# A change to a kernel

A Trainium2 kernel in Tile. Each change is traced through the code before it is run; then its result is given, and at the end why.

## The inputs

From the reference program:

~~~python
D_MODEL = 1024
BATCH = 1
SEQ = 512
DEPTH = 1
D_MIX = D_MODEL
N_MIXERS = 4
GROUP_W = D_MIX // N_MIXERS
HEAD_DIM = 64
N_HEADS_G = GROUP_W // HEAD_DIM
SSD_STATE = 128
SSD_CONV = 4
SSD_CHUNK = 128
RWKV_DECAY_LORA = 32
RWKV_A_LORA = 32
RWKV_GATE_LORA = 64
RWKV_GN_EPS = 64e-5
GLA_DK = GROUP_W // 2
GLA_HEAD_K = GLA_DK // N_HEADS_G
GLA_GATE_LORA = 16
GLA_GATE_TAU = 16.0
GLA_CHUNK = 64
MLSTM_CONV = 4
MLSTM_CHUNK = 64
N_EXPERTS = 32
TOP_K = 4
D_EXPERT = D_MODEL
SWIGLU_LIMIT = 7.0
SWIGLU_ALPHA = 1.702
EXPERT_BLOCK = 128
PLE_DIM = 256
DEEPNORM_ALPHA = (2 * DEPTH) ** 0.25
DEEPNORM_BETA = (8 * DEPTH) ** -0.25
LN_EPS = 1e-5
NORM_EPS = 1e-5
SSD_SPLITS = (GROUP_W, GROUP_W, SSD_STATE, SSD_STATE, N_HEADS_G)
RWKV_SPLITS = (GROUP_W, GROUP_W, GROUP_W, RWKV_DECAY_LORA, RWKV_A_LORA, RWKV_GATE_LORA)
GLA_SPLITS = (GLA_DK, GLA_DK, GROUP_W, GLA_GATE_LORA, GROUP_W)
MLSTM_SPLITS = (GROUP_W, GROUP_W, GROUP_W, N_HEADS_G, N_HEADS_G, GROUP_W)
~~~

The reference program's inputs, by name, type and shape:

~~~text
x: float32 [1, 512, 1024]
p: float32 [1, 1, 512, 256]
w_in: float32 [1, 1024, 3484]
w_out: float32 [1, 1024, 1024]
ln1_g: float32 [1, 1024]
ln1_b: float32 [1, 1024]
ssd_conv_w: float32 [1, 4, 512]
ssd_conv_b: float32 [1, 512]
ssd_a_log: float32 [1, 4]
ssd_dt_bias: float32 [1, 4]
ssd_d: float32 [1, 4]
ssd_norm_g: float32 [1, 256]
rwkv_mu: float32 [1, 896]
rwkv_w0: float32 [1, 256]
rwkv_w_up: float32 [1, 32, 256]
rwkv_a0: float32 [1, 256]
rwkv_a_up: float32 [1, 32, 256]
rwkv_g_up: float32 [1, 64, 256]
rwkv_k_k: float32 [1, 256]
rwkv_k_a: float32 [1, 256]
rwkv_r_k: float32 [1, 4, 64]
rwkv_ln_g: float32 [1, 256]
rwkv_ln_b: float32 [1, 256]
gla_gate_up: float32 [1, 16, 128]
gla_gate_b: float32 [1, 128]
gla_norm_g: float32 [1, 256]
mlstm_conv_w: float32 [1, 4, 512]
mlstm_conv_b: float32 [1, 512]
mlstm_i_b: float32 [1, 4]
mlstm_f_b: float32 [1, 4]
mlstm_norm_g: float32 [1, 256]
router_w: float32 [1, 1024, 32]
router_b: float32 [1, 32]
exp_w_gu: float32 [1, 32, 1024, 2048]
exp_b_gu: float32 [1, 32, 2048]
exp_w_down: float32 [1, 32, 1024, 1024]
exp_b_down: float32 [1, 32, 1024]
ple_gate_w: float32 [1, 1024, 1024]
ple_proj: float32 [1, 256, 1024]
ln2_g: float32 [1, 1024]
ln2_b: float32 [1, 1024]
~~~

## The kernel

This version passes the check below. Parts that the changes do not touch are left out, as marked.

~~~python
import math
from contextlib import ExitStack
import concourse.bass as bass
import concourse.tile as tile
from concourse import mybir
from concourse._compat import with_exitstack
F32 = mybir.dt.float32
F32R = mybir.dt.float32r
BF = mybir.dt.bfloat16
I32 = mybir.dt.int32
U32 = mybir.dt.uint32
AF = mybir.ActivationFunctionType
ALU = mybir.AluOpType
PSUM = bass.MemoryType.PSUM
DRAM = bass.MemoryType.DRAM
ALPHA = 2.0 ** 0.25
T = 512
D = 1024
E = 32
NT = 4
KT = 8
C0 = math.exp(-0.5)
SLOTS = {"rb": 14, "xh": 8, "wr": 2, "wh": 2, "wl": 2, "zb": 4, "zc": 7, "yy": 2, "rc": 4, "rd": 6, "mc": 5, "md": 4}
BANKS = {"r": 2, "o": 1, "p": 2, "m": 3}
RING2 = 8
RING3, XG, AB = 8, 2, 2
CAP = 96
NS = CAP // 32
OPT = {"conv": ("sx0",), "lnt": ("vv","va","aa","va"), "lov": ("zb",), "pl": (0,5,8,13,16,21), "pt": (), "em": 20, "wk": 6, "ml": 0, "hold": 0, "gm": (0,), "pe": 0, "order": "SABZDIgvLqmoM", "wm": (10,8,0), "bn": (), "ad": (), "rb": (2,0,3), "pf": {(0,1):15}, "ex": 4, "xq": 1, "aq": 1,  "ap": 2, "t1": (8,8), "pa": 1,  "op": ((2,1),(0,))}
EMPTY = 4096.0
BLOCKS = ["lora", "rk0", "rk1", "rr0", "rr1", "rv0", "rv1", "small", "sx0", "sx1", "sB", "sC",
          "mq0", "mq1", "mk0", "mk1", "gq", "gk"]
BI = {n: i for i, n in enumerate(BLOCKS)}
GROUPS = ["sz", "go", "mv", "gv", "mo"]
GI = {n: i for i, n in enumerate(GROUPS)}
PV = {}
def _pv(name, n):
    PV[name] = (sum(w for _, w in PV.values()), n)
# ... lines 39 to 41 left out
NPV = sum(w for _, w in PV.values())
@with_exitstack
def tile_hybrid_trunk(ctx: ExitStack, tc: tile.TileContext, A, out, dbg=None):
    nc = tc.nc
    v, s, g, pe, sy = nc.vector, nc.scalar, nc.gpsimd, nc.tensor, nc.sync
    const = ctx.enter_context(tc.tile_pool(name="const", bufs=1))
    dram = ctx.enter_context(tc.tile_pool(name="dram", bufs=1, space=DRAM))
    ident = const.tile([128, 128], F32, name="ident")
# ... lines 50 to 52 left out
    ones = const.tile([128, 128], F32, name="ones")
    v.memset(ones, 1.0)
    tri = const.tile([128, 128], F32, name="tri")
    g.affine_select(out=tri, in_=ones, compare_op=ALU.is_ge, fill=0.0, base=0,
                    pattern=[[1, 128]], channel_multiplier=-1)
    x1d = dram.tile([T, D], F32, name="x1d")
    accd = dram.tile([T, D], F32, name="accd")
    ovt = dram.tile([128, E + 2], F32, name="ovt")
    ove = dram.tile([128, 1], I32, name="ove")
    R = {
        "rankm": const.tile([128, NT, E], F32, name="rankm"),
        "aux": const.tile([128, NT, E, 5], BF, name="aux"),
        "cnt": const.tile([128, E], F32, name="cnt"),
        "biasd": dram.tile([96, 3 * D], BF, name="biasd"),
        "sel": const.tile([96, E], BF, name="sel"),
        "iota": const.tile([128, 128], BF, name="iota"), "iota3": const.tile([128, NS, 4, 32], BF, name="iota3"),
        "row": const.tile([128, 1], F32, name="row"), "auxi": const.tile([128, NT, 2], BF, name="auxi"), "mx": const.tile([128, NT, 8], F32, name="mx"), "oh": const.tile([128, NT, 4, E], BF, name="oh"),
    }
    rbp = ctx.enter_context(tc.tile_pool(name="rbp", bufs=1, side="right"))
# ... lines 72 to 76 left out
def _rsqrt(nc, pool, y, x, scale, eps, name):
    v = nc.vector
    z, a = pool.tile(y.shape, F32, name=name + "z"), pool.tile(y.shape, F32, name=name + "a")
# ... lines 80 to 84 left out
        for _ in range(3):
# ... lines 86 to 91 left out
    for _ in range(3):
# ... lines 93 to 95 left out
def mixers(tc, nc, A, rbp, dram, mix, ctx, ident, ones, tri, x1d, accd, R, dbg):
    v, s, g, pe, sy = nc.vector, nc.scalar, nc.gpsimd, nc.tensor, nc.sync
    mp = mix.enter_context(tc.tile_pool(name="mp", bufs=1))
    wk = mix.enter_context(tc.tile_pool(name="wk", bufs=1))
    wq = mix.enter_context(tc.tile_pool(name="wq", bufs=1))
    early = ExitStack()
    wrp = ctx.enter_context(tc.tile_pool(name="wrp", bufs=1, side="right"))
    wz = early.enter_context(tc.tile_pool(name="wz", bufs=1, side="right"))
    pg = mix.enter_context(tc.tile_pool(name="pg", bufs=1, space=PSUM))
    def tl(tag, shape, name, dtype=F32):
        return {"rb": rbp, "zb": wz, "zc": wz, "rd": wz, "wr": wrp, "yy": wq, "rc": wq, "mc": wq}.get(tag, wk).tile(shape, dtype, name=name, tag=tag, bufs=SLOTS[tag])
    def ps(tag, name):
        return pg.tile([128, 512], F32, name=name, tag=tag, bufs=BANKS[tag])
    def mm(o, l, r, start=True, stop=True, **kw):
        pe.matmul(o, l, r, start=start, stop=stop, **kw)
    def flat(t):
        return t.rearrange("p a b -> p (a b)")
    W2 = [128, 2, 512]
    def split(src, shape, name, hi="wh", lo="wl", raw="wr"):
        w = tl(raw, shape, name)
        sy.dma_start(w, src)
        wh, wl = tl(hi, shape, name + "h", F32R), tl(lo, shape, name + "l", F32R)
        s.activation(wh, w, AF.Copy)
        (v if (raw if raw == "zb" else name[:2]) in OPT["lov"] else g).tensor_sub(wl, w, wh.bitcast(F32))
        return wh, wl
    def wsplit(i):
        return split(A["wA"][i], [128, KT, 128], "w")
    def warm(n):
        p = ps("m", "warm")
        for _ in range(n):
            mm(p, wt[:, 0:128], wt)
    wt = mp.tile([128, 512], BF, name="wt")
# ... lines 128 to 132 left out
    pv = mp.tile([128, NPV], F32, name="pv")
    tv = mp.tile([128, 16], F32, name="tv")
    up = mp.tile([128, 256], F32, name="up")
    gup = mp.tile([128, 128], F32, name="gup")
    gv = mp.tile([128, 4, 256], F32, name="gv")
# ... lines 138 to 141 left out
    def P(name, i=0, t=pv):
        o, n = PV[name]
        assert i < n
        return t[:, o + i:o + i + 1]
    omu = mp.tile([128, 7], F32, name="omu")
    v.tensor_scalar(omu, pv[:, 0:7], -1.0, 1.0, op0=ALU.mult, op1=ALU.add)
    pvh = mp.tile([128, NPV], F32, name="pvh")
    v.tensor_scalar(pvh, pv, 0.5, None, op0=ALU.mult)
    H = lambda name, i=0: P(name, i, pvh)
    kb = mp.tile([128, 2], F32, name="kb")
# ... lines 152 to 160 left out
    m64 = mp.tile([128, 2, 64], F32, name="m64")
# ... lines 162 to 167 left out
    mbd = mp.tile([128, 128], F32, name="mbd")
    g.tensor_copy(mbd, tri)
    g.memset(mbd[0:64, 64:128], 0.0)
    idb, neg = mp.tile([128, 128], BF, name="idb"), mp.tile([128, 128], BF, name="neg")
    v.tensor_copy(idb, ident)
    v.tensor_scalar(neg, tri, -1.0, 1e9, op0=ALU.add, op1=ALU.mult)
    def masked4(p):
        mm(p, idb, neg[:, None].to_broadcast([128, 4, 128]), start=False, stop=True, skip_group_check=True)
    def proj(name):
        i = BI[name]
        wh, wl = w0 if i == 0 else wsplit(i)
        p = ps("p", "pj")
        n = 0
        for a, b in ((wh, xh), (wl, xh), (wh, xl)):
            for k in range(KT):
                if i == 0 and n in (2, 4, 6):
                    warm(OPT["wm"][1])
                mm(p, a[:, k], b[k // 2][:, k % 2], start=(n == 0), stop=(n == 3 * KT - 1))
                n += 1
        return p
    def projt(name):
        i = GI[name]
        w = [split(A["wT"][i, h], [128, 4, 256], "w") for h in range(2)]
        for c in range(NT):
            tk = slice(128 * c, 128 * c + 128)
            p = ps("p", "pt")
            n = 0
            for a, b in ((0, xh), (1, xh), (0, xl)):
                for k in range(KT):
                    mm(p[:, 0:256], b[k // 2][:, k % 2, tk], w[k // 4][a][:, k % 4], start=(n == 0), stop=(n == 3 * KT - 1))
                    n += 1
            yield p[:, 0:256]
    Y = {}
    def finish_tm(name, k, i, y, tag, pt="m"):
        if k // 2 not in Y:
            Y[k // 2] = (tl(tag, W2, name + "h", F32R), tl(tag, W2, name + "l", F32R))
# ... lines 204 to 211 left out
        if dbg is not None and name in dbg:
            sy.dma_start(dbg[name][128 * i:128 * i + 128], y)
    def rsqrt(y, x, scale, eps, name):
        _rsqrt(nc, mp, y, x, scale, eps, name)
    def shift_mix(p, i, dst):
        s.activation(dst, p, AF.Copy, scale=omu[:, i:i + 1])
        v.scalar_tensor_tensor(dst[:, 1:], p[:, :511], P("mu", i), dst[:, 1:], op0=ALU.mult, op1=ALU.add)
    HP = [(j, p, slice(64 * p, 64 * p + 64)) for j in range(2) for p in range(2)]
    def rwkv():
        lo = tl("rc", [128, 512], "lo")
# ... lines 222 to 247 left out
        ep, em, eex = tl("rb", W2, "ep"), tl("rb", W2, "em"), sgw
        s.activation(ep, cs, AF.Exp, scale=-C0 / 2)
        s.activation(em, cs, AF.Exp, scale=C0 / 2)
# ... lines 251 to 265 left out
        AR = [tl("rb", [128, 8, 2, 64], f"AR{j}") for j in range(2)]
        KB = [tl("rb", [128, 8, 2, 64], f"KB{j}") for j in range(2)]
# ... lines 268 to 272 left out
        pend = mp.tile([128, 2, 8, 1], F32, name="pend")
# ... lines 274 to 277 left out
        G = [tl("rb", [128, 2, 4, 2, 64], f"G{i}") for i in range(NT)]
        gd = dram.tile([2, NT, 2, 4, 32, 32], F32, name="gd")
# ... lines 280 to 319 left out
        td = [dram.tile([2, 2, 32, 512], F32, name=f"td{n}") for n in range(2)]
        for t_, src in zip(td, (Tx, Tn)):
            sy.dma_start(t_.rearrange("q d b n -> (q d b) n"), flat(src))
        AQ = tl("rb", [128, 32, 32], "AQ")
# ... lines 324 to 343 left out
        SS = mp.tile([128, 2, 2, 2, 64], F32, name="SS", tag="SS")
        g.memset(SS, 0.0)
        SP = mp.tile([128, 2, 64], F32, name="SP")
        def turned(c):
            tk = slice(64 * c, 64 * c + 64)
            KT_, VU = tl("rd", [128, 256], "KT"), tl("rd", [128, 4, 64], "VU")
            p_ = ps("o", "kT")
            for j in range(2):
                pe.transpose(p_[:, 128 * j:128 * j + 128], KB[j][:, c].rearrange("p a b -> p (a b)"), ident)
                pe.transpose(p_[0:64, 256 + 128 * j:384 + 128 * j], rv_[:, j, tk], ident)
            s.activation(KT_, p_[:, 0:256], AF.Copy)
            s.activation(VU[0:64].rearrange("p a b -> p (a b)"), p_[0:64, 256:512], AF.Copy)
            return KT_, VU
        ahead = turned(0)
        for c in range(8):
            i, cc = c // 2, c % 2
            S0, S1 = SS[:, c % 2], SS[:, (c + 1) % 2]
            KT_, VU = ahead
            if c < 7:
                ahead = turned(c + 1)
            W = tl("rd", [128, 4, 64], "W")
# ... lines 365 to 397 left out
            mu = mp.tile([128, 3, 4], F32, name=f"rmu{i}")
# ... lines 399 to 437 left out
    Z = {}
    q8 = lambda n: mp.tile([128, NT, 8], F32, name=n)
    q4 = lambda n: mp.tile([128, NT, 4], F32, name=n)
    def bc4(ap):
        return ap[:, None].to_broadcast([128, NT, 4])
    def group(name, fn, tag="zb"):
        t_ = Z[name] = tl(tag, [128, NT, 256], "z_" + name)
        for i, p in enumerate(projt(name)):
            if fn == "value":
                s.activation(t_[:, i], p, AF.Copy)
            else:
                s.activation(t_[:, i], p, AF.Tanh, scale=0.5)
            if fn == "silu":
                v.scalar_tensor_tensor(t_[:, i], t_[:, i], 1.0, p, op0=ALU.add, op1=ALU.mult)
    def small():
# ... lines 453 to 491 left out
        Z["la"], Z["ge"], Z["eq"] = la, ge, eq
    def wide(src, name, tag="mc"):
        t = tl(tag, [128, NT, 4, 32], name)
        g.memset(t, 0.0)
        v.tensor_copy(t[:, :, :, 0], src)
        return t.rearrange("p i h c -> p i (h c)")
    def rows_of(src, name, pt, tag):
        w = wide(src, name + "w", tag)
        p = ps(pt, name)
        for c in range(NT):
            pe.transpose(p[:, 128 * c:128 * c + 128], w[:, c], ident)
        return p
    def cols_of(rows, name, pt):
        p = ps(pt, name)
        for c in range(NT):
            pe.transpose(p[:, 128 * c:128 * c + 128], rows[:, 128 * c:128 * c + 128], ident)
        return p.rearrange("p (i h c) -> p i h c", i=NT, h=4)[:, :, :, 0]
    h64_ = lambda t: t.rearrange("p (h d) -> p h d", d=64)
    def ssd():
        sp = Z["sp"]
        xs, Bf, Cf = Z["xs"], Z["Bf"], Z["Cf"]
        sA, adt = mp.tile([128, 4], F32, name="sA"), q4("adt")
# ... lines 514 to 518 left out
        ac = mp.tile([128, 2, NT, 4], F32, name="ac")
# ... lines 520 to 526 left out
        prev = mp.tile([128, 2, 4, 64], F32, name="prev")
        for c in range(NT):
# ... lines 529 to 572 left out
            sq, sr = tl("md", [128, 256], "sq"), mp.tile([128, 2], F32, name=f"srs{c}")
# ... lines 574 to 577 left out
    def mlstm():
# ... lines 579 to 589 left out
        for i in reversed(range(NT)):
# ... lines 591 to 622 left out
            rd = mp.tile([128, 5, 4], F32, name=f"rd{i}")
# ... lines 624 to 640 left out
    def gla():
# ... lines 642 to 663 left out
        for c in range(7):
            i, cp = c // 2, c % 2
            r = slice(64 * cp, 64 * cp + 64)
            for h in range(4):
                mm(pc[cp][32 * h:32 * h + 32, 64 * i:64 * i + 64], kdt[r, i, 32 * h:32 * h + 32],
# ... lines 669 to 673 left out
        for c in range(NT):
            tk = slice(128 * c, 128 * c + 128)
            p = ps("m", "ga")
            for i in range(2):
# ... lines 678 to 685 left out
            for cp in range(2):
                if c == 0 and cp == 0:
                    continue
                t64 = slice(128 * c + 64 * cp, 128 * c + 64 * cp + 64)
                for h in range(4):
                    mm(po[64 * cp:64 * cp + 64, 64 * h:64 * h + 64], qb[h // 2][:, h % 2, t64], gs[:, 2 * c + cp],
# ... lines 692 to 695 left out
            gr = mp.tile([128, 2, 4], F32, name=f"grs{c}")
# ... lines 697 to 702 left out
    def biases():
        it = tl("md", [128, 128], "it", I32)
        g.iota(it, pattern=[[1, 128]], base=1, channel_multiplier=0)
        v.tensor_copy(R["iota"], it)
        for c in range(4):
            v.tensor_copy(R["iota3"][:, :, c], R["iota"][:, 0:CAP].rearrange("p (s t) -> p s t", t=32))
        v.tensor_scalar(i32f, it[:, 0:E], -1.0, None, op0=ALU.add)
        g.iota(it[:, 0:1], pattern=[[1, 1]], base=0, channel_multiplier=1)
        v.tensor_copy(R["row"], it[:, 0:1])
        v.tensor_copy(trib, tri)
# ... lines 713 to 718 left out
        for c in range(6):
            cc = slice(512 * c, 512 * c + 512)
            b0, bb = tl("mc", [96, 512], "b0"), tl("md", [96, 512], "bb", BF)
            for q in range(3):
                sy.dma_start(b0[32 * q:32 * q + 32], A["bias"][:, cc])
            s.activation(bb, b0, AF.Copy)
            for n in (64, 32):
                g.tensor_sub(b0[0:n], b0[0:n], bb[0:n])
                s.activation(bb[0:n], b0[0:n], AF.Copy)
            sy.dma_start(R["biasd"][:, cc], bb)
    late = dbg is None or "x1" in dbg or "acc" in dbg
    xt, L = [], {}
    def residual():
# ... lines 732 to 737 left out
        L["rb"] = mp.tile([128, E], F32, name="rb")
        sy.dma_start(L["rb"], A["rb"].to_broadcast([128, E]))
        lnT = mp.tile([128, 2, KT], F32, name="lnT")
        sy.dma_start(lnT, A["lnT"])
# ... lines 742 to 748 left out
        L["rs"] = mp.tile([128, E], F32, name="rsum")
        v.tensor_add(L["rb"], L["rb"], p[:, 0:E])
        s.activation(L["rs"], p[:, E:2 * E], AF.Copy)
        for i in range(NT):
            xt.append(tl("xh", [128, D], f"xt{i}"))
            sy.dma_start(xt[i], A["xt"][:, i])
            s.activation(xt[i], xt[i], AF.Copy, scale=ALPHA)
    def mixed(p, i, kq, w, first, last):
        tk = slice(128 * i, 128 * i + 128)
        for kk in range(2):
            for y, u in ((0, 0), (1, 0), (0, 1)):
                mm(p, Y[kq][y][:, kk, tk], w[u][:, kk], start=(first and kk + y + u == 0), stop=(last and kk + u == 2))
    def added(p, i, h, total=None):
        hs = slice(512 * h, 512 * h + 512)
        if total is None:
            v.tensor_add(xt[i][:, hs], xt[i][:, hs], p)
        else:
            v.scalar_tensor_tensor(xt[i][:, hs], p, 1.0, xt[i][:, hs], op0=ALU.mult, op1=ALU.add, accum_out=total)
    def wout(h, kq, *tags):
        return split(A["wO"][h, kq], [128, 2, 512], "wo", *tags)
    seq = ["rb"] * 7 + ["r2"] * RING2 + ["rb"] * (SLOTS["rb"] - 9) + ["wr"] * 2 + ["r3"] * RING3 + ["rb"] * 2
    room = {**SLOTS, "r2": RING2, "r3": RING3, "pp": NT}
    def raw(look=False):
        n = R["n"]
        if n < len(seq) + OPT["ex"]:
            tag = (seq[:-2] + ["pp"] * OPT["ex"] + seq[-2:])[n]
        else:
            tag = seq[(n - OPT["ex"]) % len(seq)]
        if look:
            return tag, R["at"].get(tag, 0) % room[tag]
        R["n"] += 1
        R["at"][tag] = R["at"].get(tag, 0) + 1
        return R["pools"][tag].tile([128, D], F32, name="w", tag=tag, bufs=room[tag])
    def ahead(n):
        for _ in range(n):
            R["taken"].append(raw(look=True))
            w = raw()
            sy.dma_start(w, A["we"][0, len(R["pre"])])
            R["pre"].append(w)
    R["pre"], R["raw"], R["n"], R["at"], R["taken"] = [], raw, 0, {}, []
    R["peek"] = lambda: raw(look=True)
    def outproj():
        for h in range(2):
            banks = {}
            for n, kqs in enumerate(((2, 1), (0,))):
                w = [wout(h, kq) for kq in kqs]
                ahead(OPT["pf"].get((n, h), 0))
                for i in reversed(range(NT)):
                    if n == 0:
                        banks[i] = ps("pr"[i % 2], "mix")
                    for kq, u in zip(kqs, w):
                        mixed(banks[i], i, kq, u, kq == 2, kq == 0 and not (h == 1 and OPT["hold"]))
                    if n == 1 and not (h == 1 and OPT["hold"]):
                        added(banks[i], i, h)
        return banks
    mx = R["mx"]
    mi = mp.tile([128, NT, 8], U32, name="mi")
    st = mp.tile([128, NT, 2], F32, name="st")
    ag = mp.tile([128, NT, 2], F32, name="ag")
    rs = mp.tile([128, NT, 2], F32, name="rs")
    mskb = mp.tile([128, NT, E], BF, name="mskb")
    i32f = mp.tile([128, E], F32, name="i32f")
    trib, onb = mp.tile([128, 128], BF, name="trib"), mp.tile([128, 128], BF, name="onb")
    def norm1(i):
        for h in range(2):
            if h == 1 and OPT["hold"]:
                p = banks[i]
                mixed(p, i, 3, w3[h], False, True)
            else:
                p = ps("m" if OPT["hold"] else "pr"[(i + h) % 2], "mix")
                mixed(p, i, 3, w3[h], True, True)
            added(p, i, h, st[:, i, h:h + 1])
        v.tensor_scalar(ag[:, i, 0:1], st[:, i, 0:1], st[:, i, 1:2], -1.0 / D, op0=ALU.add, op1=ALU.mult)
        s.activation(mp.tile([128, D], BF, name="dev", tag="SS"), xt[i], AF.Square, bias=ag[:, i, 0:1], accum_out=ag[:, i, 1:2])
        rsqrt(rs[:, i, 0:1], ag[:, i, 1:2], 1.0 / D, 1e-5, f"ln{i}")
    def apply1(i):
        for h in range(2):
            y, hs = xt[i][:, 512 * h:512 * h + 512], slice(512 * h, 512 * h + 512)
            ln = OPT["lnt"][i][h]
            if ln == "v":
                v.scalar_tensor_tensor(y, y, ag[:, i, 0:1], L["ln1_g"][:, hs], op0=ALU.add, op1=ALU.mult)
                v.scalar_tensor_tensor(y, y, rs[:, i, 0:1], L["ln1_b"][:, hs], op0=ALU.mult, op1=ALU.add)
            else:
                if ln == "a":
                    v.tensor_mul(rs[:, i, 1:2], ag[:, i, 0:1], rs[:, i, 0:1])
                    s.activation(y, y, AF.Identity, scale=rs[:, i, 0:1], bias=rs[:, i, 1:2])
                else:
                    g.tensor_scalar(y, y, ag[:, i, 0:1], rs[:, i, 0:1], op0=ALU.add, op1=ALU.mult)
                g.tensor_mul(y, y, L["ln1_g"][:, hs])
                g.tensor_add(y, y, L["ln1_b"][:, hs])
        L["x", i] = (s if OPT["xq"] else sy).dma_start(x1d[128 * i:128 * i + 128], xt[i]).ins
        if i and OPT["aq"] == 0:
            (s if OPT["xq"] else sy).dma_start(accd[128 * i:128 * i + 128], xt[i])
        if dbg is not None and "acc" not in dbg:
            sy.dma_start(dbg["x1"][128 * i:128 * i + 128], xt[i])
    def router(i):
        lgt, oh = L["lgt"], R["oh"]
        xT = tl("xh", [128, KT, 128], "xT")
        for h in range(2):
            p = ps("m", "x1T")
            for k in range(4):
                pe.transpose(p[:, 128 * k:128 * k + 128], xt[i][:, 512 * h + 128 * k:512 * h + 128 * k + 128], ident)
            s.activation(flat(xT[:, 4 * h:4 * h + 4]), p, AF.Copy)
        p = ps("m", "lg")
        for k in range(KT):
            mm(p[:, 0:E], xT[:, k], L["rwg"][:, k], start=(k == 0), stop=(k == KT - 1))
        v.scalar_tensor_tensor(lgt[:, i], L["rs"], ag[:, i, 0:1], p[:, 0:E], op0=ALU.mult, op1=ALU.add)
        v.scalar_tensor_tensor(lgt[:, i], lgt[:, i], rs[:, i, 0:1], L["rb"], op0=ALU.mult, op1=ALU.add)
        v.max(mx[:, i], lgt[:, i])
        v.max_index(mi[:, i], mx[:, i], lgt[:, i])
        v.tensor_tensor(oh[:, i], i32f[:, None].to_broadcast([128, 4, E]),
                        mi[:, i, 0:4, None].to_broadcast([128, 4, E]), op=ALU.is_equal)
        with nc.allow_low_precision(reason="sums of one 1 and three 0"):
            v.tensor_reduce(mskb[:, i], oh[:, i].rearrange("p a e -> p e a"), axis=mybir.AxisListType.X, op=ALU.add)
    rwkv()
    v.tensor_scalar(gv[:, 1:4], gv[:, 1:4], 0.5, None, op0=ALU.mult)
    def xs():
        Z["xs"] = [conv(f"sx{j}", "scw", "scb", j) for j in range(2)]
    def bc():
        Z["Bf"] = conv("sB", "scw", "scb", 2)
        Z["Cf"] = conv("sC", "scw", "scb", 3)
    def go():
        group("go", "silu")
        for i in range(NT):
            g.tensor_mul(Z["go"][:, i], Z["go"][:, i], gv[:, 2])
    def qk():
        for nm, i in (("mq", 0), ("mk", 2)):
            Z[nm] = tl("rb", W2, nm)
            for j in range(2):
                conv(f"{nm}{j}", "mcw", "mcb", i + j, Z[nm][:, j])
    def mvs():
        Z["mv"] = mp.tile([128, NT, 4, 65], F32, name="mv")
        g.memset(Z["mv"][:, :, :, 64:65], 1.0)
        for i, p in enumerate(projt("mv")):
            s.activation(Z["mv"][:, i, :, 0:64], h64_(p), AF.Copy)
    todo = {"S": small, "A": xs, "B": bc, "Z": lambda: group("sz", "silu"), "D": ssd, "I": biases, "g": go,
            "v": lambda: group("gv", "value"), "L": gla, "q": qk, "m": mvs, "o": lambda: group("mo", "tanh", "rb"),
            "M": mlstm}
    for c in OPT["order"]:
        todo[c]()
    early.close()
    R["bp"] = ctx.enter_context(tc.tile_pool(name="bp", bufs=1, side="right"))
    R["bias"] = R["bp"].tile([96, 3 * D], BF, name="bias")
    R["ring2"] = ctx.enter_context(tc.tile_pool(name="ring2", bufs=RING2, side="right"))
    R["pools"] = {"rb": rbp, "wr": wrp, "r2": R["ring2"]}
    if late:
        residual()
# ... lines 896 to 898 left out
        sy.dma_start(R["bias"], R["biasd"])
    if not late:
        return
    for i in reversed(range(NT)):
# ... lines 903 to 910 left out
    if OPT["aq"] >= 2:
        with tc.issue_after(L["x", 0]):
            for i in reversed(range(OPT["aq"] - 2, NT)):
                s.dma_start(accd[128 * i:128 * i + 128], xt[i])
    p = ps("r", "rank")
    for i in range(NT):
# ... lines 917 to 923 left out
def moe(ctx, tc, nc, A, ident, rbp, R, x1d, accd, ovt, ove, out, dbg):
    v, s, g, pe, sy = nc.vector, nc.scalar, nc.gpsimd, nc.tensor, nc.sync
    ring2, bias = R["ring2"], R["bias"]
    xp = ctx.enter_context(tc.tile_pool(name="xp", bufs=1))
    xg = [xp.tile([128, NS, 256], F32, name=f"xg{i}", tag=f"xg{i}") for i in range(XG)]
    g.memset(xg[0], 0.0)
    ep = ctx.enter_context(tc.tile_pool(name="ep", bufs=1))
    hp = ctx.enter_context(tc.tile_pool(name="hp", bufs=1))
    dp = ctx.enter_context(tc.tile_pool(name="dp", bufs=2))
    R["pools"]["r3"] = ctx.enter_context(tc.tile_pool(name="ring3", bufs=RING3))
    tp = ctx.enter_context(tc.tile_pool(name="tp", bufs=1))
    R["pools"]["pp"] = tp
    ppt = []
    pp = ctx.enter_context(tc.tile_pool(name="pp", bufs=1, space=PSUM))
    def bank(tag, name):
        return pp.tile([128, 512], F32, name=name, tag=tag, bufs={"tr": 2, "gu": 3, "dn": 3}[tag])
    x1q, accq = (t.rearrange("t (c n) -> (t c) n", c=4) for t in (x1d, accd))
    ixs = ep.tile([128, E, NS], I32, name="ixs")
    gate = ep.tile([128, E, NS], F32, name="gate")
    off = ep.tile([128, 1], F32, name="off")
    for c in range(4):
        g.memset(off[32 * c:32 * c + 32], 4 * EMPTY + c)
    def onehots(e, pool):
        pt = pool.tile([128, NT, NS, 128], BF, name="pt")
        for i in range(NT):
            v.tensor_scalar(pt[:, i].rearrange("p s c -> p (s c)"), R["iota3"].rearrange("p s c t -> p (s c t)"),
                            R["rankm"][:, i, e:e + 1], None, op0=ALU.is_equal)
        return pt
    def place(e, src):
        t = dp.tile([128, NS], F32, name="tok")
        v.tensor_add(t, src[:, :, 0], src[:, :, 1])
        return v.tensor_scalar(ixs[:, e], t, 4.0, off, op0=ALU.mult, op1=ALU.add)
    def picked(pt, rhs, n):
        p = bank("tr", "tr")
        m = None
        for s_ in range(NS):
            for i in range(NT):
                m = ordered(pe.matmul(p[:, 8 * s_:8 * s_ + n], pt[:, i, s_], rhs(i), start=(s_ == 0 and i == 0),
                                      stop=(s_ == NS - 1 and i == NT - 1), skip_group_check=True))
        d = dp.tile([128, NS, 5], F32, name="d")
        v.tensor_copy(d[:, :, 0:n], p[:, 0:8 * NS].rearrange("p (a b) -> p a b", b=8)[:, :, 0:n])
        return m, d
    state = {"pin": False}
    def ordered(m):
        if state["pin"]:
            tc.keep_in_program_order(m)
        return m
    def first():
        m, d = picked(onehots(0, ep), lambda i: R["auxi"][:, i], 2)
        x = place(0, d)
        return m.ins, x.ins, load(0)
    def gates():
        mx, oh = R["mx"], R["oh"]
        gt, gs = ep.tile([128, NT, 4], F32, name="gt"), ep.tile([128, NT], F32, name="gs")
        v.tensor_tensor(gt, mx[:, :, 0:4], mx[:, :, 0:1].to_broadcast([128, NT, 4]), op=ALU.subtract)
        s.activation(gt, gt, AF.Exp)
        v.tensor_reduce(gs, gt, axis=mybir.AxisListType.X, op=ALU.add)
        v.reciprocal(gs, gs)
        v.scalar_tensor_tensor(gt, gt, 1.0 / ALPHA, gs[:, :, None].to_broadcast([128, NT, 4]), op0=ALU.mult, op1=ALU.mult)
        og = dp.tile([128, NT, 4, E], F32, name="og", bufs=1)
        v.tensor_tensor(og, oh, gt[:, :, :, None].to_broadcast([128, NT, 4, E]), op=ALU.mult)
        gw = ep.tile([128, NT, E], F32, name="gw")
        v.tensor_reduce(gw, og.rearrange("p t a e -> p t e a"), axis=mybir.AxisListType.X, op=ALU.add)
        for q in range(2):
            g.tensor_copy(R["aux"][:, :, :, q], R["auxi"][:, :, q:q + 1].to_broadcast([128, NT, E]))
        for q in range(2, 5):
            v.tensor_copy(R["aux"][:, :, :, q], gw)
            if q < 4:
                v.tensor_sub(gw, gw, R["aux"][:, :, :, q])
    def dispatch(e):
        _, d = picked(onehots(e, dp), lambda i: R["aux"][:, i, e], 5)
        if e:
            place(e, d)
        t = dp.tile([128, NS], F32, name="gsum")
        v.tensor_add(t, d[:, :, 2], d[:, :, 3])
        v.tensor_add(gate[:, e], t, d[:, :, 4])
    def load(e):
        for s_ in range(NS):
            last = g.indirect_dma_start(out=xg[e % XG][:, s_], out_offset=None, in_=x1q,
                                        in_offset=bass.IndirectOffsetOnAxis(ap=ixs[:, e, s_:s_ + 1], axis=0),
                                        bounds_check=4 * T - 1, oob_is_err=False).ins
        return last
    ring, kept, waits = [], {}, {}
    def unit(tag_of, src):
        if R["pre"]:
            ring.append(R["pre"].pop(0))
            return True
        tag, n = R["peek"]()
        old = waits.get((tag, n))
        if old is not None and not kept[old]:
            return False
        w = R["raw"]()
        sy.dma_start(w, src)
        waits[tag, n] = len(ring)
        ring.append(w)
        return True
    srcs = []
    for e in range(E):
        if e == OPT["em"]:
            srcs += [A["pT"], A["pproj"][0], A["pproj"][1]]
        srcs += [A["we"][e, u] for u in range(24)]
    base = lambda e: 24 * e + (3 if e >= OPT["em"] else 0)
    npre = len(R["pre"])
    for i, (tag, n) in enumerate(R["taken"]):
        waits[tag, n] = i
    def pump():
        while len(ring) < len(srcs) and unit(None, srcs[len(ring)]):
            pass
    for i in range(len(srcs)):
        kept[i] = False
    def used(i):
        kept[i] = True
        pump()
    def turned(sources, name):
        p = bank("tr", "tr")
        out = []
        for n, src in enumerate(sources):
            for j in range(2):
                ordered(pe.transpose(p[:, 256 * n + 128 * j:256 * n + 128 * j + 128], src[:, 128 * j:128 * j + 128], ident))
        for n, nm in enumerate(name):
            t = hp.tile([128, 2, 128], F32, name=nm, tag=nm[0], bufs=2 * NS)
            s.activation(t.rearrange("p a b -> p (a b)"), p[:, 256 * n:256 * n + 256], AF.Copy)
            out.append(t)
        return out
    def xq(e, s_):
        return xg[e % XG][:, s_]
    def opened(e, tag, o, w):
        p = bank(tag, tag)
        sel = R["sel"][:, e:e + 1].to_broadcast([96, 32])
        for c in range(4):
            with tc.issue_after(mm0) if e == 0 else ExitStack():
                ordered(pe.matmul(p[32 * c:32 * c + 32, 0:w], sel, bias[:, o + w * c:o + w * c + w], start=True, stop=False,
                                  tile_position=(0, 32 * c)))
        return p
    def up(p, e, xT, ks, last):
        for k in ks:
            for c in range(4):
                w = ring[base(e) + 2 * k + c // 2][:, 512 * (c % 2):512 * (c % 2) + 512]
                ordered(pe.matmul(p[32 * c:32 * c + 32], xT[:, k % 2, 32 * (k // 2):32 * (k // 2) + 32], w,
                                  start=False, stop=(k == KT - 1), tile_position=(0, 32 * c)))
            if last:
                used(base(e) + 2 * k)
                used(base(e) + 2 * k + 1)
    def down(p, e, hT, ks, last):
        m = None
        for k in ks:
            for c in range(4):
                w = ring[base(e) + 16 + k][:, 256 * c:256 * c + 256]
                m = ordered(pe.matmul(p[32 * c:32 * c + 32, 0:256], hT[:, k % 2, 32 * (k // 2):32 * (k // 2) + 32], w,
                                      start=False, stop=(k == KT - 1), tile_position=(0, 32 * c)))
            if last:
                used(base(e) + 16 + k)
        return m
    def swiglu(p):
        a, b, c = (dp.tile([128, 256], F32, name=n, tag=n, bufs=AB) for n in "abc")
        v.tensor_scalar(a, p[:, 0:256], 7.0, None, op0=ALU.min)
        s.activation(c, a, AF.Sigmoid, scale=1.702)
        v.tensor_scalar(b, p[:, 256:512], 7.0, -7.0, op0=ALU.min, op1=ALU.max)
        v.scalar_tensor_tensor(b, b, 1.0, a, op0=ALU.add, op1=ALU.mult)
        v.tensor_mul(b, b, c)
        return b
    def put(e, s_, p):
        y = dp.tile([128, 256], F32, name="y", bufs=4)
        last = s.activation(y, p[:, 0:256], AF.Copy, scale=gate[:, e, s_:s_ + 1]).ins
        x = g.indirect_dma_start(out=accq, out_offset=bass.IndirectOffsetOnAxis(ap=ixs[:, e, s_:s_ + 1], axis=0),
                                          in_=y, in_offset=None, compute_op=ALU.add, bounds_check=4 * T - 1,
                                          oob_is_err=False).ins
        for o in added if s_ else ():
            tc.declare_no_dep(x, o, reason="groups of one expert's slots hold different tokens, so they add to different rows")
        if not s_:
            added.clear()
        added.append(x)
        return last, x
    added = []
    def embed():
        at = base(OPT["em"]) - 3
        pT, *pw = ring[at:at + 3]
        for i in range(NT):
            ppt.append(tp.tile([128, D], F32, name=f"pp{i}", tag="pp", bufs=NT))
            tk = slice(128 * i, 128 * i + 128)
            for h in range(2):
                p = bank("gu", "emb")
                n = slice(512 * h, 512 * h + 512)
                for k in range(2):
                    ordered(pe.matmul(p, pT[:, 512 * k:512 * k + 512][:, tk], pw[k][:, n], start=(k == 0), stop=(k == 1)))
                s.activation(ppt[i][:, n], p, AF.Copy)
        for i in range(3):
            used(at + i)
    def blocks():
        fl, pos, M = (ep.tile([128, 4, E], F32, name=n) for n in ("ofl", "opos", "oM"))
        for b in range(4):
            v.tensor_scalar(fl[:, b], R["cnt"], 128.0 * b + CAP, None, op0=ALU.is_gt)
        f2 = lambda t: t.rearrange("p a b -> p (a b)")
        on = ep.tile([128, 4 * E], F32, name="oon")
        v.memset(on, 1.0)
        v.tensor_tensor_scan(f2(pos), on, f2(fl), 0.0, op0=ALU.mult, op1=ALU.add)
        tot = ep.tile([128, 1], I32, name="otot")
# ... lines 1121 to 1123 left out
        tab = ep.tile([128, E + 2], F32, name="otab")
# ... lines 1125 to 1130 left out
        idx = ep.tile([128, E], F32, name="oidx")
        v.scalar_tensor_tensor(idx, R["iota"][:, 0:E], -1.0, tab[:, 0:E], op0=ALU.add, op1=ALU.mult)
        v.tensor_reduce(tab[:, E + 1:E + 2], idx, axis=mybir.AxisListType.X, op=ALU.add)
        ei = ep.tile([128, 1], I32, name="oei")
# ... lines 1135 to 1137 left out
        row = ep.tile([1, 128], I32, name="orow")
        sy.dma_start(row, ove.rearrange("p o -> o p"))
        return tot, row
    def overflow(then):
        with tc.tile_pool(name="ov", bufs=1) as ov:
            n = nc.values_load(tot[0:1, 0:1], min_val=0, max_val=24)
            with tc.For_i(0, n, 1) as j:
                e = nc.values_load(row[0:1, bass.ds(j, 1)], engines=[mybir.EngineType.SP], min_val=0, max_val=E - 1)
                tab = ov.tile([128, E + 2], F32, name="tab")
                sy.dma_start(tab, ovt[bass.ds(j, 1)].to_broadcast([128, E + 2]))
                w32 = ov.tile([128, NT, E], F32, name="w32")
                rk = ov.tile([128, NT, 4], F32, name="rk")
# ... lines 1150 to 1156 left out
                ax = ov.tile([128, NT, 5], BF, name="ax")
                v.tensor_copy(ax[:, :, 0:2], R["auxi"])
                v.tensor_copy(ax[:, :, 2:5], rk[:, :, 1:4])
                pt = ov.tile([128, NT, 128], BF, name="pt")
                p = bank("tr", "tr")
                for i in range(NT):
                    v.tensor_scalar(pt[:, i], R["iota"], rk[:, i, 0:1], None, op0=ALU.is_equal)
                    pe.matmul(p[:, 0:5], pt[:, i], ax[:, i], start=(i == 0), stop=(i == NT - 1))
                d = ov.tile([128, 8], F32, name="d")
                gi_ = ov.tile([128, 1], I32, name="gi")
# ... lines 1167 to 1170 left out
                def big(name):
                    return ring2.tile([128, D], F32, name=name, tag="r2", bufs=RING2)
                x = big("x")
                g.memset(x, 0.0)
                g.indirect_dma_start(out=x, out_offset=None, in_=x1d,
                                     in_offset=bass.IndirectOffsetOnAxis(ap=gi_, axis=0),
                                     bounds_check=T - 1, oob_is_err=False)
                def turn_(src, n, name):
                    t = big(name).rearrange("p (k t) -> p k t", t=128)
                    for h in range(n // 4):
                        p = bank("tr", "tr")
                        for k in range(4):
                            pe.transpose(p[:, 128 * k:128 * k + 128], src[:, 512 * h + 128 * k:512 * h + 128 * k + 128],
                                         ident)
                        v.tensor_copy(t[:, 4 * h:4 * h + 4].rearrange("p a b -> p (a b)"), p)
                    return t
                def product(ps, xT, units, view, o):
                    for k in range(KT):
                        wt = big("wt")
                        sy.dma_start(wt[:, None], A["we"][bass.ds(e, 1), units[k]].rearrange("o p n -> p o n"))
                        for i in range(2):
                            pe.matmul(ps[i], xT[:, k], view(wt, i), start=(k == 0), stop=(k == KT - 1))
                    bb = big("bb")
                    sy.dma_start(bb, A["bias"][bass.ds(e, 1), o:o + D].to_broadcast([128, D]))
                    for i in range(2):
                        t = view(bb, i)
                        v.tensor_add(t, t, ps[i].rearrange("p (c n) -> p c n", n=256))
                    return bb
                gl_ = lambda t, i: t.rearrange("p (c g n) -> p c g n", c=2, g=2)[:, :, i]
                dn_ = lambda t, i: t.rearrange("p (i c n) -> p i c n", i=2, c=2)[:, i]
                xT = turn_(x, KT, "xT")
                act = big("act")
# ... lines 1203 to 1215 left out
                v.tensor_scalar(y, y, d[:, 3:4], None, op0=ALU.mult)
                g.indirect_dma_start(out=accd, out_offset=bass.IndirectOffsetOnAxis(ap=gi_, axis=0),
                                     in_=y, in_offset=None, compute_op=ALU.add, bounds_check=T - 1, oob_is_err=False)
                then()
# ... lines 1220 to 1222 left out
    xT = turned([xq(0, 0), xq(0, 1)], ["x0", "x1"]) + turned([xq(0, 2)], ["x2"])
    with tc.issue_after(ix0), tc.issue_after(ld0):
        n = T if OPT["aq"] == 1 else 128 if OPT["aq"] == 0 else 128 * (OPT["aq"] - 2)
        if n:
            g.dma_start(accd[0:n], x1d[0:n])
        for t in xg[1:]:
            g.memset(t, 0.0)
        gates()
    for e in range(E):
        more = e + 1 < E
        pu = opened(e, "gu", 0, 512)
        up(pu, e, xT[0], range(KT), False)
# ... lines 1235 to 1237 left out
        h1 = swiglu(pu)
        if e == 0:
            dispatch(0)
            dispatch(1)
            load(1)
            tot, row = blocks()
        if e + 2 < E:
            dispatch(e + 2)
        if e and e + 1 < E:
            load(e + 1)
        pu = opened(e, "gu", 0, 512)
        up(pu, e, xT[2], range(4), True)
        hT = turned([h0, h1], ["h0", "h1"])
        up(pu, e, xT[2], range(4, KT), True)
        h2 = swiglu(pu)
        if e == OPT["em"]:
            embed()
        pd = [opened(e, "dn", 2048, 256) for _ in range(2)]
        down(pd[0], e, hT[0], range(KT), False)
        put(e, 0, pd[0])
        down(pd[1], e, hT[1], range(4), False)
        nxt = turned([xq(e + 1, 0), xq(e + 1, 1)], ["x0", "x1"]) if more else []
        t = turned([h2] + [xq(e + 1, 2)] * more, ["h2", "x2"][:1 + more])
        hT += t[:1]
        xT = nxt + t[1:]
        down(pd[1], e, hT[1], range(4, KT), False)
        put(e, 1, pd[1])
        pd.append(opened(e, "dn", 2048, 256))
        down(pd[2], e, hT[2], range(KT), True)
        last, put_ = put(e, 2, pd[2])
    state["pin"] = False
    turn = [0]
    def weights(src, pools, q=sy):
        turn[0] += 1
        w = ring2.tile([128, D], F32, name="w", tag="r2", bufs=RING2)
        q.dma_start(w, src)
        hi, lo = (pools[i][0].tile([128, D], F32R, name=x, tag=pools[i][1], bufs=pools[i][2]) for i, x in enumerate(("wh", "wl")))
        s.activation(hi, w, AF.Copy)
        (g if turn[0] % 8 in OPT['pt'] else v).tensor_sub(lo, w, hi.bitcast(F32))
        return hi, lo
    r3 = R["pools"]["r3"]
    def transposed(src):
        hi, lo = (r3.tile([128, KT, 128], F32R, name="h" + x, tag="r3", bufs=RING3) for x in "hl")
        for h in range(2):
            p = bank("tr", "tr")
            for k in range(4):
                pe.transpose(p[:, 128 * k:128 * k + 128], src[:, 512 * h + 128 * k:512 * h + 128 * k + 128], ident)
            p = p.rearrange("p (k t) -> p k t", t=128)
            s.activation(hi[:, 4 * h:4 * h + 4], p, AF.Copy, scale=ALPHA)
            v.scalar_tensor_tensor(lo[:, 4 * h:4 * h + 4], p, ALPHA, hi[:, 4 * h:4 * h + 4].bitcast(F32), op0=ALU.mult,
                                   op1=ALU.subtract)
        return hi, lo
    p = bank("gu", "warm")
    for _ in range(36):
        tc.keep_in_program_order(pe.matmul(p, R["iota"], R["oh"].rearrange("p i a e -> p (i a e)"), start=True, stop=True))
    with tc.issue_after(last), tc.issue_after(put_):
        wg = [weights(A["pgw"][k], ((rbp, "rb", SLOTS["rb"]),) * 2 if k < SLOTS["rb"] // 2 else ((r3, "r3", RING3),) * 2,
                      q=sy if k < OPT["wk"] else g) for k in range(KT)]
    tl = ctx.enter_context(tc.tile_pool(name="tl", bufs=1))
    l2 = []
    def finish():
        hs = []
        for i in range(NT):
            hs.append(ring2.tile([128, D], F32, name=f"h{i}", tag="r2", bufs=RING2))
            for n, q in ((slice(0, 512), sy), (slice(512, D), s)):
                d = q.dma_start(hs[i][:, n], accd[128 * i:128 * i + 128, n]).ins
                hl = d if q is sy else hl
            if dbg is not None and "acc" in dbg:
                sy.dma_start(dbg["acc"][128 * i:128 * i + 128], hs[i])
        if not l2:
            l2.extend(xp.tile([128, D], F32, name=n, tag=f"xg{i}") for i, n in enumerate(("l2g", "l2b")))
            for t_, n in zip(l2, ("ln2_g", "ln2_b")):
                with tc.issue_after(hl):
                    sy.dma_start(t_, A[n].to_broadcast([128, D]))
        for i in range(NT):
            hT = transposed(hs[i])
            cuts = [slice(0, 512), slice(512, D)] if i < NT - 1 else [slice(0, 512), slice(512, 768), slice(768, D)]
            st = tl.tile([128, 3, 6], F32, name="st", bufs=2)
            q = None
            for h, n in enumerate(cuts):
                w = n.stop - n.start
                p = bank("gu", "gu")[:, :w]
                with tc.issue_after(q) if i and h else ExitStack():
                    for k in range(KT):
                        (xh, xl), (wh, wl) = [t[:, k] for t in hT], [t[:, n] for t in wg[k]]
                        pe.matmul(p, xh, wh, start=(k == 0), stop=False)
                        pe.matmul(p, xl, wh, start=False, stop=False)
                        q = pe.matmul(p, xh, wl, start=False, stop=(k == KT - 1)).ins
                a = dp.tile([128, 512], F32, name="sg", tag="gs"[h % 2] + "t", bufs=1)[:, :w]
                s.activation(a, p, AF.Sigmoid)
                v.tensor_mul(a, a, ppt[i][:, n])
                v.scalar_tensor_tensor(hs[i][:, n], hs[i][:, n], ALPHA, a, op0=ALU.mult, op1=ALU.add)
                v.bn_stats(st[:, h], hs[i][:, n])
            ag = tl.tile([128, 4], F32, name="ag", bufs=2)
            v.bn_aggr(ag[:, 0:2], st[:, 0:len(cuts)].rearrange("p a b -> p (a b)"))
            _rsqrt(nc, tl, ag[:, 2:3], ag[:, 1:2], 1.0, 1e-5, f"ln2{i}")
            for h in range(2):
                n = slice(512 * h, 512 * h + 512)
                v.scalar_tensor_tensor(hs[i][:, n], hs[i][:, n], ag[:, 0:1], l2[0][:, n], op0=ALU.subtract, op1=ALU.mult)
                v.scalar_tensor_tensor(hs[i][:, n], hs[i][:, n], ag[:, 2:3], l2[1][:, n], op0=ALU.mult, op1=ALU.add)
                sy.dma_start(out[0, 128 * i:128 * i + 128, n], hs[i][:, n])
    finish()
    overflow(finish)
_INS = ['x', 'p', 'w_in', 'w_out', 'ln1_g', 'ln1_b', 'ssd_conv_w', 'ssd_conv_b', 'ssd_a_log', 'ssd_dt_bias', 'ssd_d',
# ... lines 1342 to 1345 left out
_OUTS = [((1, 512, 1024), 'float32')]
def _lay_out(inp, experts=True):
# ... lines 1348 to 1365 left out
    small[:, 96:112] = w[:, o_gl + 512:o_gl + 528]
    wa = np.stack([small if n == "small" else w[:, cols[n]:cols[n] + 128] for n in BLOCKS])
    r["wA"] = wa.reshape(len(BLOCKS), KT, 128, 128).transpose(0, 2, 1, 3)
    wt = np.stack([w[:, cols[n]:cols[n] + 256] for n in GROUPS])
    r["wT"] = wt.reshape(len(GROUPS), 2, 4, 128, 256).transpose(0, 1, 3, 2, 4)
    r["gv"] = np.concatenate([np.repeat(a["ssd_d"][0], 64), a["ssd_norm_g"][0], a["gla_norm_g"][0],
                              a["mlstm_norm_g"][0]])[None]
    f = lambda z, n: z.reshape(n, 128).T
    pv = [f(a["rwkv_mu"][0], 7), f(a["rwkv_w0"][0], 2), f(a["rwkv_a0"][0], 2), f(a["rwkv_k_k"][0], 2),
          f(a["rwkv_k_a"][0], 2), f(a["rwkv_r_k"][0].reshape(-1), 2), f(a["rwkv_ln_g"][0], 2),
# ... lines 1376 to 1386 left out
    r["rw"] = a["router_w"][0].reshape(KT, 128, E).transpose(1, 0, 2)
    for o, n in (("rb", "router_b"), ("ln1_g", "ln1_g"), ("ln1_b", "ln1_b"), ("ln2_g", "ln2_g"), ("ln2_b", "ln2_b")):
        r[o] = a[n]
    r["lnT"] = np.stack([a[n][0].reshape(KT, 128).T for n in ("ln1_g", "ln1_b")], 1)
# ... lines 1391 to 1396 left out
    r["pproj"] = a["ple_proj"][0].reshape(2, 128, D)
    r["pgw"] = a["ple_gate_w"][0].reshape(KT, 128, D)
    return {k: np.ascontiguousarray(v) for k, v in r.items()}
def kernel(**inputs):
# ... lines 1401 to 1406 left out
    arrays, A = {}, {}
    for name, a in _lay_out({n: inputs[n] for n in _INS}).items():
        arrays[f"in_{name}_dram"] = a
        A[name] = nc.dram_tensor(f"in_{name}_dram", a.shape, _mybir.dt.from_np(a.dtype), kind="ExternalInput").ap()
    outs = []
    for i, (shape, dtype) in enumerate(_OUTS):
        dt = _mybir.dt.from_np(_np.dtype(dtype))
        outs.append(nc.dram_tensor(f"out_{i}_dram", shape, dt, kind="ExternalOutput").ap())
    with _tile.TileContext(nc, schedule_with_timeline_sim=True) as tc:
        tile_hybrid_trunk(tc, A, *outs)
    r = _run(nc, [arrays], core_ids=[0])
    return r.results[0]["out_0_dram"]
~~~

## The check

Each version is built for the chip and then run in the instruction-level simulator with its race detector on. The run must end, and the outputs must be finite and agree with the reference within bounds. A version can fail by a data race, a semaphore race, a deadlock, NaN or inf, wrong values, a read of memory that it has not written, or a refusal by the build. The simulator fills memory that was never written with NaN and refuses most reads of bytes that still belong to an earlier tile. Tile gives a tile its slot at its first write; tiles of one tag take their slots in the order in which the code first writes them, while other ready work may be reordered; a deadlock over slots is found when the kernel is built. The race detector takes semaphore waits and drains, with what follows from them, as order. Queue order serves between TensorE's matmuls and transposes, except in the row-tile case below; on another engine it does not order a compute instruction's write after an earlier compute instruction's read, whatever the distance. It also counts as data races, when nothing orders them, two engines on one PSUM bank and 32-partition quadrant, reads included; two matmuls from different row tiles of one tiling mode into one bank and quadrant; and two Pool instructions in which different Q7 cores both read or both write the same 16 partitions, the cores being counted from each operand's start partition. A wait on an engine's compute instruction covers its earlier compute instructions. Most reads of SBUF or PSUM bytes last written under another tensor's name are refused, padding included.

## Change 1, to the kernel above

~~~diff
--- before.py
+++ after.py
@@ -964,6 +964,15 @@
         v.tensor_copy(d[:, :, 0:n], p[:, 0:8 * NS].rearrange("p (a b) -> p a b", b=8)[:, :, 0:n])
         return m, d
     state = {"pin": False}
+    wg = []
+    def gateweights(n):
+        for k in range(len(wg), len(wg) + n):
+            w = ring[base(E - 1) - KT + k]
+            pool, tag, n_ = (R["pools"]["r3"], "r3", RING3) if k < RING3 // 2 else (rbp, "rb", SLOTS["rb"])
+            hi, lo = (pool.tile([128, D], F32R, name=x, tag=tag, bufs=n_) for x in ("wh", "wl"))
+            s.activation(hi, w, AF.Copy)
+            v.tensor_sub(lo, w, hi.bitcast(F32))
+            wg.append((hi, lo))
     def ordered(m):
         if state["pin"]:
             tc.keep_in_program_order(m)
@@ -1021,8 +1030,10 @@
     for e in range(E):
         if e == OPT["em"]:
             srcs += [A["pT"], A["pproj"][0], A["pproj"][1]]
+        if e == E - 1:
+            srcs += [A["pgw"][k] for k in range(KT)]
         srcs += [A["we"][e, u] for u in range(24)]
-    base = lambda e: 24 * e + (3 if e >= OPT["em"] else 0)
+    base = lambda e: 24 * e + (3 if e >= OPT["em"] else 0) + (KT if e == E - 1 else 0)
     npre = len(R["pre"])
     for i, (tag, n) in enumerate(R["taken"]):
         waits[tag, n] = i
@@ -1262,19 +1273,13 @@
         xT = nxt + t[1:]
         down(pd[1], e, hT[1], range(4, KT), False)
         put(e, 1, pd[1])
+        if not more:
+            gateweights(4)
         pd.append(opened(e, "dn", 2048, 256))
         down(pd[2], e, hT[2], range(KT), True)
-        last, put_ = put(e, 2, pd[2])
+        put(e, 2, pd[2])
+    gateweights(KT - 4)
     state["pin"] = False
-    turn = [0]
-    def weights(src, pools, q=sy):
-        turn[0] += 1
-        w = ring2.tile([128, D], F32, name="w", tag="r2", bufs=RING2)
-        q.dma_start(w, src)
-        hi, lo = (pools[i][0].tile([128, D], F32R, name=x, tag=pools[i][1], bufs=pools[i][2]) for i, x in enumerate(("wh", "wl")))
-        s.activation(hi, w, AF.Copy)
-        (g if turn[0] % 8 in OPT['pt'] else v).tensor_sub(lo, w, hi.bitcast(F32))
-        return hi, lo
     r3 = R["pools"]["r3"]
     def transposed(src):
         hi, lo = (r3.tile([128, KT, 128], F32R, name="h" + x, tag="r3", bufs=RING3) for x in "hl")
@@ -1288,20 +1293,16 @@
                                    op1=ALU.subtract)
         return hi, lo
     p = bank("gu", "warm")
-    for _ in range(36):
+    for _ in range(32):
         tc.keep_in_program_order(pe.matmul(p, R["iota"], R["oh"].rearrange("p i a e -> p (i a e)"), start=True, stop=True))
-    with tc.issue_after(last), tc.issue_after(put_):
-        wg = [weights(A["pgw"][k], ((rbp, "rb", SLOTS["rb"]),) * 2 if k < SLOTS["rb"] // 2 else ((r3, "r3", RING3),) * 2,
-                      q=sy if k < OPT["wk"] else g) for k in range(KT)]
     tl = ctx.enter_context(tc.tile_pool(name="tl", bufs=1))
     l2 = []
     def finish():
         hs = []
         for i in range(NT):
             hs.append(ring2.tile([128, D], F32, name=f"h{i}", tag="r2", bufs=RING2))
-            for n, q in ((slice(0, 512), sy), (slice(512, D), s)):
-                d = q.dma_start(hs[i][:, n], accd[128 * i:128 * i + 128, n]).ins
-                hl = d if q is sy else hl
+            for n in (slice(0, 512), slice(512, D)):
+                hl = sy.dma_start(hs[i][:, n], accd[128 * i:128 * i + 128, n]).ins
             if dbg is not None and "acc" in dbg:
                 sy.dma_start(dbg["acc"][128 * i:128 * i + 128], hs[i])
         if not l2:
~~~

### Trace

1. The diff, hunk by hunk.
 - New list `wg` and helper `gateweights(n)`. It reads `ring[base(E - 1) - KT + k]` and writes F32R pairs `wh`, `wl`, in tag "r3" for `k < RING3 // 2` and in tag "rb" otherwise.
 - `srcs` gains the eight `A["pgw"][k]` before the last expert's 24 units, and `base(E-1)` gains KT.
 - In the last expert, `gateweights(4)` follows `put(e, 1, pd[1])`, and `gateweights(KT - 4)` follows the loop. `weights`, `turn`, `last` and `put_` go.
 - Warm matmuls drop from 36 to 32. The `issue_after` block with the old `wg` goes.
 - In `finish`, both halves of each `hs[i]` load are issued from `sy`, where one came from `s`.

2. Indices. With OPT["em"] = 20, `base(30)` = 720 + 3 = 723 and `base(31)` = 744 + 3 + 8 = 755. `srcs` has 30 experts' 720 units, 3 embed units, expert 30's 24, 8 gate units and 24 more, 779 in all. Expert 30 covers 723..746, the gate units 747..754, expert 31 755..778. `base(E-1) - KT + k` gives 747 + k, which matches. `embed` reads `base(20) - 3` = 480, unchanged.

3. Which slots do these take? `seq` has 7 rb, 8 r2, 5 rb, 2 wr, 8 r3, 2 rb, so 32 entries. Past n = 36 the tag is `seq[(n - 4) % 32]`. For n = 747, 743 % 32 = 7, so the eight gate units sit at positions 7..14, all r2. Expert 31's u0..u4 are rb, u5 and u6 wr, u7..u14 r3, u15 and u16 rb, u17..u23 rb. That fills rb with 14 and r3 with 8.

4. No line calls `used` on 747..754, so `kept` stays False there. Does `unit` stall on it? It returns False only when a later unit reuses the slot, and the reuse distance is 32. Unit 747 would be followed by 779, which does not exist. Unit 778 replaces 746, expert 30's u23, whose `used` comes in that expert's last `down`. So the whole ring is issued by the end of expert 30. The suspicion closes on the count of exactly 8 + 24 = 32.

5. First group, `gateweights(4)`, k = 0..3. `RING3 // 2` = 4, so all four take `R["pools"]["r3"]`, tag "r3", bufs 8. Two tiles each make 8 tiles. They replace u7..u14 of expert 31. Those are read by `up`, whose last call `up(pu, e, xT[2], range(4, KT), True)` stands earlier in the code, so their slots are released without help from what follows. Each pair is written by `s.activation(hi, w, AF.Copy)` and then `v.tensor_sub(lo, ...)`. Reads come from SBUF and the gate unit was filled by `sy.dma_start(w, src)` under the same tile. After this, every one of the eight r3 slots holds a gate-weight tile.

6. Second group, k = 4..7, 8 tiles in "rb" of 14 slots. The rb units are u0..u4 and u15..u23. The latest readers are the `down(pd[2], ...)` matmuls, earlier in the code. This group gets its slots and leaves 6 rb slots uncommitted.

7. Who uses tag "r3" afterwards? `transposed(src)` is unchanged:
 `hi, lo = (r3.tile([128, KT, 128], F32R, name="h" + x, tag="r3", bufs=RING3) for x in "hl")`.
 It is called in `finish` for i = 0 as `hT = transposed(hs[i])`. The first write of `hi` is `s.activation(hi[:, 4 * h:4 * h + 4], p, AF.Copy, scale=ALPHA)`. That is the ninth r3 tile counted from the first gate tile, so it needs one of the eight gate tiles to be released.

8. When is a gate tile released? Its last readers are `pe.matmul(p, xh, wh, start=(k == 0), stop=False)` and the two next to it, for i = 0..3 and every cut, and again in `overflow(finish)` through `then()`. A tile's slot is freed only after all its accessors. The earliest of those matmuls takes `xh` from `hT`, which is what `transposed(hs[0])` must write. So the cycle is: write of `hi` for i = 0 waits for a slot in r3; each r3 slot waits for the matmuls on wg[0..3]; those matmuls wait for `hi`.

9. Could another slot break it? The pool "ring3" is opened with `bufs=RING3` = 8 and the tag has bufs 8. Free rb slots belong to another pool and another tag. In the passing code the count was different: `k < SLOTS["rb"] // 2` = 7 pairs went to rb, 14 tiles, and only k = 7 went to r3, 2 tiles. Six r3 slots were left, three `transposed` pairs. With the change zero are left, so even the first pair has no room. Nothing in the timing or engine order alters this count.

10. The r2 side. `hs` takes 4 tiles in tag "r2". The eight gate units there are read by ScalarE and VectorE copies only, which depend on nothing in `finish`, so these slots are released. The loads of `accd` on `sy` read DRAM after the accumulating DMAs in `put`; Tile orders the accesses of the tile `accd` whichever queue issues them. The removal of `issue_after(last)` and `issue_after(put_)` takes only ordering edges, while the data dependencies remain.

11. The warm matmuls. `R["iota"]` and `R["oh"]` are unchanged; 32 instead of 36 writes into one bank of "gu" leave no reader affected. In `gateweights`, the closures `ring`, `base`, `rbp` and `R["pools"]["r3"]` all exist before the first call at e = 31. The F32R outputs and the `bitcast(F32)` input match the removed helper's forms, so no operand rule is newly touched.

12. Weighing. Ring indices, the missing `used`, the rb group and the r2 tiles close. The r3 count does not close: eight slots, eight gate tiles live to the end of `finish`, and two more tiles needed before the first of their readers can run. This holds on every schedule, and a slot deadlock is found when the kernel is built, before any value is computed. The forecast is a deadlock over tag "r3".

Verdict before the run: it deadlocks (chance of passing: 3 in 100).

### Result

The version deadlocked.

~~~text
DeadlockException: Deadlock detected!
Tile hh_15892 (needed by I-15899, InstActivation from kernel.py::1291) is waiting for a slot of tag 'r3' of pool 'ring3' (bufs=8); all of that tag's slots are held by wh_15766, wh_15770, wh_15774, wh_15778, wl_15767, wl_15771, wl_15775, wl_15779.
Tile tr_15990 (needed by I-15991, InstMatmult from kernel.py::1289) is waiting for a slot of tag 'tr' (without tag= or offset=, a tile's tag is its name) of pool 'pp' (bufs=2); all of that tag's slots are held by tr_15894, tr_15901.
If the tiles on a line above must be live at the same time, raise bufs= for their tag or give some of them another tag.
  line 1416, in kernel: with _tile.TileContext(nc, schedule_with_timeline_sim=True) as tc:
~~~

## Trying a fix

Steps 7 to 9 found this fault: `hh_15892` is the first `transposed` tile, and the eight holders `wh_15766` to `wl_15779` are wg[0..3]. The `tr` line follows from it. Seven pairs belong in rb's 14 slots and one in r3, as before the change.

~~~diff
--- before.py
+++ after.py
@@ -969,5 +969,5 @@
         for k in range(len(wg), len(wg) + n):
             w = ring[base(E - 1) - KT + k]
-            pool, tag, n_ = (R["pools"]["r3"], "r3", RING3) if k < RING3 // 2 else (rbp, "rb", SLOTS["rb"])
+            pool, tag, n_ = (R["pools"]["r3"], "r3", RING3) if k < KT - SLOTS["rb"] // 2 else (rbp, "rb", SLOTS["rb"])
             hi, lo = (pool.tile([128, D], F32R, name=x, tag=tag, bufs=n_) for x in ("wh", "wl"))
             s.activation(hi, w, AF.Copy)
~~~

Only k = 0 stays in r3, so six of its slots serve `transposed`, as in the passing kernel. The new risk is in rb: `gateweights(4)` now wants six tiles while only u0 to u4 are already read, so its sixth waits for a `down(pd[2], ...)` matmul. That matmul reads nothing from the gate tiles, so no cycle forms. All 14 rb slots end up held, also as before; a fault hidden by the build failure remains possible. Chance of passing: 88 in 100.

The patched version passed the check.

The run confirms that this split builds and passes; the patched version was not run on a chip. It cures the fault and keeps the early conversion, but gives up "r3" as the home of k = 1..3. The forecast's "only u0 to u4 are already read" is false: `up` also reads u15, so the sixth rb tile waits for no `down`. By count, `k < 3` would leave `transposed` two slots; no run tried that.

## Why change 1 failed

A slot is freed only after the last access to its tile, and the message states the rule that decides the case: all slots of the tag are held by tiles still live. Before the change a single gate pair lived in "r3", so the tiles that `transposed` writes ahead of the first gate matmul always found room.

On a chip. The build stops while the instructions are being ordered, so no program exists and nothing reaches a chip.

The trace in hindsight. Steps 7 to 9 decided it and hold. Step 12 is wrong that two more tiles are needed before the first reader of the gate tiles: `v.tensor_sub` reads `wh` earlier, and the first gate matmul reads `xh` but not `xl`. The next matmul reads `xl` with the same `wh`, so the block stands. The unit indices and tags of steps 2 and 3 hold on a recount. The `tr` wait in the message was not foreseen; it likely follows from the same block. The patched version keeps the missing `used` call, the single-queue loads and the 32 warm matmuls, so its pass bears out steps 4, 10 and 11 for the check as a whole, though no run tested one of these alone.

To carry over. When a change moves long-lived tiles to another tag, count the tiles live at once against that tag's `bufs`, including those that must be written before the last reader of the moved tiles can run.
